# A change to a kernel

A Trainium2 kernel in raw Bass. Each change is traced through the code before it is run; then its result is given, and at the end why.

## The inputs

From the reference program:

~~~python
D_MODEL = 1024
BATCH = 1
SEQ = 512
DEPTH = 1
CTX_LEN = 256
GRID_W = 64
EPS = 1e-6
HEAD_DIM = 64
ROPE_THETA = 10000.0
ATT_HEADS = 8
ATT_KV_HEADS = 2
ATT_GROUP = ATT_HEADS // ATT_KV_HEADS
WINDOW = 128
ATT_BLOCK = 128
ATT_Q_W = ATT_HEADS * HEAD_DIM
ATT_KV_W = ATT_KV_HEADS * HEAD_DIM
SSM_HEADS = 8
SSM_HEAD_DIM = 64
SSM_INNER = SSM_HEADS * SSM_HEAD_DIM
SSM_GROUPS = 2
SSM_STATE = 64
SSM_CONV = 3
SSM_CHUNK = 128
SSM_BC_W = SSM_GROUPS * SSM_STATE
SSM_XBC_W = SSM_INNER + 2 * SSM_BC_W
DT_MIN = 0.001
DT_MAX = 0.1
FNET_GROUPS = 8
FNET_GROUP_DIM = 64
FNET_WIDTH = FNET_GROUPS * FNET_GROUP_DIM
SCONV_WIDTH = 512
SCONV_K = 3
N_BRANCHES = 4
BRANCH_W = 512
IN_SIZES = (ATT_Q_W, ATT_KV_W, ATT_KV_W, SSM_INNER, SSM_XBC_W, 2 * SSM_HEADS, FNET_WIDTH, 3 * SCONV_WIDTH)
IN_PROJ_W = sum(IN_SIZES)
N_EXPERTS = 32
N_EXPERT_GROUPS = 8
EXPERTS_PER_GROUP = N_EXPERTS // N_EXPERT_GROUPS
TOP_K = 2
D_EXPERT = 512
EXPERT_BLOCK = 128
~~~

The reference program's inputs, by name, type and shape:

~~~text
x: float32 [1, 512, 1024]
c: float32 [1, 1024]
ctx: float32 [1, 256, 1024]
c_ctx: float32 [1024]
norm1_w: float32 [1, 1024]
norm2_w: float32 [1, 1024]
w_ada: float32 [1, 1024, 6144]
b_ada: float32 [1, 6144]
w_in: float32 [1, 1024, 4112]
attn_sink: float32 [1, 8]
ssm_conv_w: float32 [1, 3, 768]
ssm_conv_b: float32 [1, 768]
ssm_dt_bias: float32 [1, 2, 8]
ssm_a_log: float32 [1, 2, 8]
ssm_d: float32 [1, 8]
ssm_norm_w: float32 [1, 512]
sconv_w: float32 [1, 3, 512]
w_gate: float32 [1, 1024, 4096]
b_gate: float32 [1, 4096]
w_branch: float32 [1, 4, 512, 1024]
w_o: float32 [1, 1024, 1024]
w_router: float32 [1024, 32]
router_bias: float32 [32]
moe_w1: float32 [1, 32, 1024, 512]
moe_w3: float32 [1, 32, 1024, 512]
moe_w2: float32 [1, 32, 512, 1024]
final_norm_w: float32 [1024]
~~~

## The kernel

This version passes the check below. Parts that the changes do not touch are left out, as marked.

~~~python
from contextlib import ExitStack
import numpy as np
import concourse.bass as bass
from concourse import mybir
F32 = mybir.dt.float32
FR = mybir.dt.float32r
I32 = mybir.dt.int32
U32 = mybir.dt.uint32
ALU = mybir.AluOpType
ACT = mybir.ActivationFunctionType
AX = mybir.AxisListType
P = 128
D, KD = 1024, 8
S, NCH = 512, 4
SC, NCC = 256, 2
EPS = 1e-6
NEG = -1.0e30
HD = 64
NE, NG, EPG = 32, 8, 4
BLK = 128
SLOTS = 3
MAXH = 2 * S // (BLK // 2 + 1)
MAXU = SLOTS * MAXH
UNIT = 4096
TILE = 1024
RING, HI_RING = 5, 3
ROUNDS = MAXU // SLOTS
HALF = BLK // 2
NTAB = 2 * (MAXU + 4)
UM = 3 * NTAB
UM_N = UM + 3
VD = P + 16
C_ID, C_LE, C_GE, C_LT, C_GT, C_ONE, C_PERM, C_BD, C_MASK = 0, 128, 256, 384, 512, 640, 768, 896, 1152
C_N = C_MASK + 7 * 128
Q_G1, Q_G2, Q_GF, Q_BADA, Q_BG, Q_CW, Q_CB, Q_SW, Q_SN, Q_C, Q_EPS, Q_EPS4, Q_ZERO, Q_IOTA, Q_DUMP, Q_DST = (
    0, 8, 16, 24, 72, 104, 122, 128, 140, 144, 160, 161, 162, 163, 164, 165)
Q_N = 173
R_DTB, R_ALOG, R_D, R_SINK, R_RB, R_IE, R_IG, R_IB, R_IH = 0, 16, 32, 40, 48, 80, 112, 120, 248
R_N = 376
MIX_ORDER = (3, 2, 0, 1)
def timeline():
    t = [("mr", 0), ("mr", 1), ("ssq",), ("mr", 2), ("ssqc",), ("mr", 3), ("mod", 0)]
    t += [("v",), ("vc",), ("dt",)]
    macc = 0
    def tile(*jobs):
        nonlocal t, macc
        t += [*jobs, ("macc", macc)]
        if macc > 4 and macc % 4 == 1:
            t += [("mod", macc // 4)]
        macc += 1
    for m in range(6):
        tile(("xbc", m), ("xbcc", m))
    tile(("k",), ("kc",))
    for m in range(4):
        tile(("fu", m), *([("rot", 0)] if m == 0 else []))
    t += [("dec",)]
    for m in range(4):
        tile(("q", m), *([("rot", m)] if m else []))
    for m in range(4):
        tile(("cg", m), *([("rot", 4)] if m == 0 else []))
        tile(("sx", m))
        tile(("bg", m))
    for i in range(4):
        tile(("zk", i))
    t += [("macc", 31)] + [("z", c) for c in range(NCH)]
    t += [("xtr", c) for c in (4, 5, 0, 1, 2, 3)] + [("btr", 0), ("btr", 1), ("mod", 8)]
    att_step = 0
    def attention():
        nonlocal att_step
        h, att_step = att_step, att_step + 1
        even = h % 2 == 0
        return ([("O", h // 2 - 2)] * (even and h >= 4) + [("T", h - 2)] * (2 <= h < 34) + [("S", h // 2)] * (even and h < 32))
    t += [("V", 0), ("V", 1), ("F", 0)] + attention() + [("V", 2), ("F", 1)] + attention()
    t += [("V", 3), ("F", 2)] + attention() + [("F", 3)] + attention()
    ssm = [("st", d, k) for k in range(5) for d in range(2)]
    for c in range(NCH):
        for g in range(2):
            ssm += [("G", c, g), ("seg", c, g, 0), ("seg", c, g, 1), ("yoff", c, g), ("y", c, g)]
    ssm += [("ynorm",)] + [None] * 3 + [("ytr", c) for c in range(NCH)]
    point = 0
    def side():
        nonlocal point
        point += 1
        if point % 2 == 1 and att_step < 35:
            return attention()
        if ssm and (point % 2 == 0 or point % 4 == 3 or len(ssm) < 5):
            return [x for x in [ssm.pop(0)] if x]
        return []
    for i, n in enumerate(MIX_ORDER):
        if i == 3:
            t += [x for x in ssm if x]
            ssm = []
        for d in range(8):
            t += [("gate", n, d)] + side() + side() + [("proj", n, d)] + side() + side()
    for d in range(8):
        t += [("wo", d)] + ([("sw",)] if d == 1 else []) + ([("rtk", d - 2)] if d > 1 else [])
    t += [("rtk", 6), ("ssq2",), ("rtk", 7), ("rt",)] + [("h2tr", c) for c in range(NCH)] + [("cnt",), ("bexp",), ("tab",)]
    return t
def tile_of(s):
    k = s[0]
    if k in ("xbc", "xbcc"):
        return "xbc", s[1]
    if k in ("k", "kc"):
        return (k[0],)
    if k in ("fu", "q", "cg", "sx", "bg", "zk", "gate", "wo", "macc"):
        return s
    if k == "proj":
        return "branch", s[1], s[2] // 2
    return None
def is_split(x):
    return x[0] not in ("macc", "branch")
def tile_order():
    steps, order, first, last = timeline(), [], {}, {}
    for i, s in enumerate(steps):
        x = tile_of(s)
        if x is not None:
            if x not in last:
                order.append(x)
                first[x] = i
            last[x] = s
    cut = [x for x in order if is_split(x)]
    need = dict(first)
    for i, x in enumerate(cut):
        need[x] = first[cut[i - 2]] - 0.5 if i > 1 else 0
    soonest = len(steps)
    for x in reversed(order):
        if x[0] != "macc":
            soonest = need[x] = min(need[x], soonest)
    return sorted(order, key=lambda x: need[x]), last
ROT3 = {"xbc", "xbcc", "k", "kc", "v", "vc", "fu", "q", "rot", "cg", "sx", "bg", "wo"}
def bank_plan(steps):
    used, plan, rot = {}, {}, 0
    for s in steps:
        k = s[0]
        if k in ROT3:
            b = rot % 3
            rot += 1
        elif k in ("gate", "proj", "O"):
            b = ("gate", "proj", "O").index(k)
        elif k == "S":
            b = 3
        elif k == "sw":
            b = 5
        elif k == "h2tr":
            b = 3 + s[1] % 2 * 2
        elif k in ("V", "T"):
            b = 5
        elif k in ("xtr", "btr", "F", "ytr"):
            b = 3 + s[1] % 2 * 4
        elif k in ("G", "y") and s[1] >= 2:
            b = 3
        elif k == "seg" and s[1] >= 2 and s[3]:
            b = 5
        elif k == "ssq2" or s == ("mod", 0):
            b = 0
        elif k == "ssqc":
            b = 1
        elif k == "ssq":
            b = 3
        elif k in ("ynorm", "macc", "zk", "rtk", "dt"):
            continue
        elif k == "mr":
            b = 4 + s[1]
        elif k == "z":
            b = 3 + s[1]
        elif k == "rt":
            b = 7
        elif k == "cnt":
            b = 2
        elif k == "tab":
            b = 2
        else:
            b = 7
        used[b] = used.get(b, 0) + 1
        plan[s] = (b, used[b])
        if k == "S" and len(head(2 * s[1])[3]) > 4:
            used[2] = used.get(2, 0) + 1
            plan["S5", s[1]] = (2, used[2])
    return plan
def head(h):
    blk, g, j = h // 8, h % 2, h // 2 % 4
    if blk == 0:
        return blk, g, j, [0, 1, 4, 5], 3 * P
    keys = [4, 5] + [c for c in (blk - 1, blk, blk + 1) if c < NCH]
    return blk, g, j, keys, 0
def hd_index(h):
    return h % 2 * 4 + h // 2 % 4
def chunk_cols(c):
    return c * P if c < NCH else S + 2 + (c - NCH) * P
class Tally:
    def __init__(self, eng):
        self.eng, self.count, self.last = eng, {}, None
    def __call__(self, sem, value=None):
        n = self.count.get(sem.name, 0) + 1 if value is None else value
        self.count[sem.name] = n
        self.last = (sem, n)
        return sem, 1
    def settle(self):
        if self.last:
            self.eng.wait_ge(*self.last)
            self.last = None
def build(nc, xT, ctxT, adaw, stream, consts, cossin, dft, cols, rows, wv, wrt, umap, wa, wb, w2, h2d, ybuf, outT):
    ctx = ExitStack()
    BASE = 16512
    def at(name, off, shape, dt=F32):
        return nc.alloc_sbuf_tensor_at(name, shape, dt, offset=BASE + off)
    ring = at("ring", 0, [P, RING, TILE])
    ring_lo = at("ring_lo", 0, [P, RING, TILE], FR)
    ring_hi = at("ring_hi", RING * TILE * 4, [P, HI_RING, TILE], FR)
    Hhi = at("Hhi", 32768, [P, KD, S], FR)
    Hlo = at("Hlo", 177344, [P, KD, S], FR)
    ada = [at(f"ada{i}", o, [P, UNIT]) for i, o in enumerate((32768, 73728, 90112, 177344))]
    modrow = at("modrow", 110784, [2, 4, S])
    ada_ring = at("ada_ring", 149696, [P, 2, TILE])
    Hx = at("Hx", 141504, [P, KD, S])
    hcx = at("hcx", 157888, [P, KD, SC])
    hchi = at("hchi", 118976, [P, KD, SC], FR)
    hclo = at("hclo", 49152, [P, KD, SC], FR)
    mhi = at("mhi", 110784, [P, KD, S], FR)
    mlo = at("mlo", 49152, [P, KD, S], FR)
    dftm = at("dftm", 49152, [P, 2, NCH, S])
    merged = at("merged", 49152, [P, KD, S])
    sq = at("sq", 49152, [P, 12, S])
    ropet = at("ropet", 65536, [P, 4, S])
    V = at("V", 65536, [P, 2, NCH * 256])
    E = at("E", 65536, [P, 2, S])
    Am = at("Am", 65536 + 4096, [P, 2, S])
    pads = at("pads", 73728, [P, 2, 772])
    acc = at("acc", 73728 + 6176, [P, 2, 772])
    th = at("th", 73728 + 12352, [P, 2, 772])
    sc = at("sc", 73728, [P, 3, 640])
    gth = at("gth", 73728 + 10240, [P, S])
    xdd = at("xdd", 73728 + 12288, [P, S])
    ytmp = at("ytmp", 73728 + 14336, [P, 3, 256])
    amx = at("amx", 73728 + 17408, [P, 32, 8])
    xbcT = at("xbcT", 92288, [P, 6, 770])
    prevS = at("prevS", 92288, [P, 2, NCH, 256])
    tmpS = at("tmpS", 92288 + 8192, [P, 2, 256])
    Gm = at("Gm", 92288 + 10240, [P, 2, P])
    uT = at("uT", 110784, [P, NCH, S])
    attT = at("attT", 118976, [P, 4, S])
    qT = at("qT", 127168, [P, 4, S])
    dts = at("dts", 127168, [P, 8, 96])
    WV = at("WV", 130240, [P, KD, VD])
    ssmT = at("ssmT", 127168, [P, 4, S])
    kT = at("kT", 135360, [P, S])
    kcT = at("kcT", 137408, [P, SC])
    vt = at("vt", 138432, [P, 6, P])
    scT = at("scT", 141504, [P, 4, S])
    zs = at("zs", 149696, [P, NCH, S])
    xs = at("xs", 157888, [P, 6, S])
    btm = at("btm", 157888 + 12288, [P, 6, P])
    cs = at("cs", 173248, [P, 2, S])
    xd = at("xd", 173248, [P, 2, S])
    H = at("H", 177344, [P, KD, S])
    CT = at("CT", 193728, [P, C_N])
    o = 193728 + C_N * 4
    def up(n):
        return (n + 31) // 32 * 32
    QC = at("QC", o, [P, Q_N]); o += up(Q_N * 4)
    RW = at("RW", o, [P, R_N]); o += up(R_N * 4)
    rsx = at("rsx", o, [P, S]); macc = [at("macc0", o, [P, S]), at("macc1", 170176, [P, S])]; mtmp = at("mtmp", o, [P, S]); o += up(2048)
    mods = at("mods", o, [P, 48, 2]); o += up(384)
    A1 = at("A1", o, [P, KD, 2]); o += up(64)
    half = at("half", o, [P, 56]); o += up(224)
    sil = at("sil", o, [P, 16]); o += up(64)
    dtv = at("dtv", o, [P, 6, 16]); o += up(384)
    dta = at("dta", o, [P, 6, 16]); o += up(384)
    ea = at("ea", o, [P, 16]); o += up(64)
    dec = at("dec", o, [P, 6, 48]); o += up(1152)
    wdd = at("wdd", o, [P, 6, 16]); o += up(384)
    cds = at("cds", o, [P, 6, 2, 4]); o += up(192)
    sqw = at("sqw", o, [P, 1]); o += 32
    yst = at("yst", o, [P, 12]); o += up(64)
    rsc = at("rsc", o, [P, SC])
    PT = [at("PT0", 73728 + 7680, [P, 640]), at("PT1", o, [P, 640])]; o += 2560
    assert o <= 229368 - BASE, o
    ering = at("ering", 0, [P, SLOTS, 3, UNIT])
    sqs = at("sqs", 32768, [P, KD, S])
    hA = at("hA", 81920, [P, KD, S])
    h2t = at("h2t", 114688, [P, NCH, D])
    m0 = SLOTS * 3 * UNIT * 4
    WR = at("WR", m0, [P, KD, NE]); m0 += 1024
    um = at("um", m0, [P, UM_N]); m0 += up(UM_N * 4)
    ru = at("ru", m0, [P, 2]); m0 += 32
    vrow = at("vrow", m0, [P, 2, NTAB]); m0 += up(2 * NTAB * 4)
    swk = at("swk", m0, [P, KD, NE]); g16 = at("g16", m0, [P, 4, NCH, 16]); m0 += 1024
    swv = at("swv", m0, [P, NE]); m0 += 128
    rst = at("rst", m0, [P, 2, NCH]); m0 += 32
    lg = at("lg", m0, [P, NCH, NE]); m0 += 512
    both = at("both", m0, [P, 2, NCH, NE]); sel = at("sel", m0, [P, NCH, NE]); m0 += 512
    selm = at("selm", m0, [P, NCH, NE]); m0 += 512
    oh = at("oh", m0, [P, 2, NCH, NE]); m0 += 1024
    asg = at("asg", m0, [P, NCH, NE]); m0 += 512
    w32 = at("w32", m0, [P, NCH, NE]); m0 += 512
    w32b = at("w32b", m0, [P, NCH, NE]); m0 += 512
    g8 = at("g8", m0, [P, 6, NCH, 8]); m0 += 768
    sml = at("sml", m0, [P, 16, NCH]); m0 += 256
    cnt = at("cnt", m0, [P, 4, NE]); m0 += 512
    ucat = at("ucat", m0, [P, 4, 2 * NE]); m0 += 1024
    slotf = at("slotf", m0, [P, 2, NCH]); m0 += 32
    wts = at("wts", m0, [P, 2, NCH]); m0 += 32
    bex = at("bex", m0, [P, 2 * NE]); m0 += 256
    bec = at("bec", m0, [P, 2]); m0 += 32
    brow = at("brow", m0, [1, P], I32); m0 += 512
    nbk = at("nbk", m0, [1, 2], I32); m0 += 32
    bpf = at("bpf", m0, [P, 4, 8]); m0 += 128
    bpi = at("bpi", m0, [P, 2, 8], I32); m0 += 64
    tabd = at("tabd", m0, [P, NTAB], U32); m0 += up(NTAB * 4)
    tabt = at("tabt", m0, [P, NTAB], U32); m0 += up(NTAB * 4)
    idx = at("idx", m0, [P, 4], U32); m0 += 32
    xr = [at(f"xr{h}", m0 + 2048 * h, [P, S]) for h in range(2)]; m0 += 4096
    pa = at("pa", m0, [P, NCH + 1, NE])
    onep = at("onep", m0 + 2048, [P, 8, BLK]); oneb = at("oneb", m0 + 6144, [P, 8, NTAB])
    xs_ = [at(f"xs_{h}", m0 + 2048 * h, [P, S]) for h in range(2)]; m0 += 4096
    ysb = [at(f"ysb{h}", m0 + 2048 * h, [P, S]) for h in range(2)]; m0 += 4096
    sg = [at(f"sg{h}", m0 + 1024 * h, [P, S // 2]) for h in range(2)]; m0 += 2048
    at_ = [at(f"at_{h}", m0 + 1024 * h, [P, S // 2]) for h in range(2)]; m0 += 2048
    assert m0 <= 177344, m0
    gat = at("gat", 0, [P, 2, NCH, D])
    fin = at("fin", 32768, [P, NCH, D])
    sq3 = at("sq3", 49152, [P, KD, S])
    x2 = at("x2", 98304, [P, KD, S])
    rs2 = at("rs2", 114688, [P, S])
    psum = ctx.enter_context(nc.psum_tensor("psum", [P, 8, 512], F32))
    def bk(b, n=1):
        return psum[:, b:b + n, :].rearrange("p b n -> p (b n)")
    steps = timeline()
    plan = bank_plan(steps)
    full = [ctx.enter_context(nc.semaphore(f"bank_full{i}")) for i in range(8)]
    empty = [ctx.enter_context(nc.semaphore(f"bank_read{i}")) for i in range(8)]
    def sem(name):
        return ctx.enter_context(nc.semaphore(name))
    x_in, c_in, const_in, cs_in, dft_in, small_in = map(sem, "x_in c_in const_in cs_in dft_in small_in".split())
    tile_in = [sem(f"tile_in{i}") for i in range(RING)]
    ada_tile = [sem(f"ada_tile{i}") for i in range(2)]
    ada_in = [sem(f"ada_in{i}") for i in range(4)]
    hi_ready, lo_ready, hhi_ready, hlo_ready, zk_done, mhi_ready, mlo_ready = map(
        sem, "hi_ready lo_ready hhi_ready hlo_ready zk_done mhi_ready mlo_ready".split())
    wv_in, macc_ready, sum_ready = sem("wv_in"), sem("macc_ready"), sem("sum_ready")
    x_again, wr_in, um_in = sem("x_again"), sem("wr_in"), sem("um_in")
    dve_c, act_c, pool_c = sem("dve_chain"), sem("act_chain"), sem("pool_chain")
    sq_ready, silu_e, sil_ready = map(sem, "sq_ready silu_e sil_ready".split())
    hm_ready, h_ready, padz = map(sem, "hm_ready h_ready padz".split())
    conv_done, tanh_done, xbc_ready, rope_ready = map(sem, "conv_done tanh_done xbc_ready rope_ready".split())
    dt_abs, dt_exp, dta_ready, ea_ready, wdd_ready, cds_ready = map(sem, "dt_abs dt_exp dta_ready ea_ready wdd_ready cds_ready".split())
    z_tanh, sc_ready = sem("z_tanh"), sem("sc_ready")
    smax_ready, exp_done, prob_ready = sem("smax_ready"), sem("exp_done"), sem("prob_ready")
    xdd_ready, am_ready, xd_ready = map(sem, "xdd_ready am_ready xd_ready".split())
    m_ready, gm_ready, y_done, ysq_done, ystd, ynorm_done = map(sem, "m_ready gm_ready y_done ysq_done ystd ynorm_done".split())
    gate_done, merge_done = sem("gate_done"), sem("merge_done")
    xt_full, xs_ready, h_full, sig_ready, a1_done, act_ready = [
        [sem(f"{name}{h}") for h in range(2)] for name in "xt_full xs_ready h_full sig_ready a1_done act_ready".split()]
    at_full, at_ready, y_full, y_read, y_out, xr_in = [
        [sem(f"{name}{h}") for h in range(2)] for name in "at_full at_ready y_full y_read y_out xr_in".split()]
    w13_free, xr_zero, idx_used, gathers_out, rows_home = map(sem, "w13_free xr_zero idx_used gathers_out rows_home".split())
    idx_ready = [sem(f"idx_ready{q}") for q in range(4)]
    w_in = [[sem(f"w_in{j}_{k}") for k in range(3)] for j in range(SLOTS)]
    gat_in, h2_out, tab_ready = [sem(f"gat_in{c}") for c in range(NCH)], sem("h2_out"), sem("tab_ready")
    fin_ready, fT_full, x2_ready, sq3_ready, ssq3_full, std3, out_ready, out_done, lg_ready, slot_ready = map(
        sem, "fin_ready fT_full x2_ready sq3_ready ssq3_full std3 out_ready out_done lg_ready slot_ready".split())
    sq2_ready, ha_ready, sum2_ready, half_ready = map(sem, "sq2_ready ha_ready sum2_ready half_ready".split())
    sq7_ready, swk_ready, rst_ready = map(sem, "sq7_ready swk_ready rst_ready".split())
    rexp, asg_ready, pa_ready, bex_ready, oneb_ready, route_done = map(
        sem, "rexp asg_ready pa_ready bex_ready oneb_ready route_done".split())
    order, last_use = tile_order()
    raw_index = {}
    for x in order:
        same = sum((y[0] == "macc") == (x[0] == "macc") for y in raw_index)
        raw_index[x] = same
    split_tiles = [x for x in order if is_split(x)]
    split_index = {x: i for i, x in enumerate(split_tiles)}
    split_at = {}
    for s_ in timeline():
        x_ = tile_of(s_)
        if x_ in split_index and x_ not in [tile_of(q_) for q_ in split_at]:
            if split_index[x_] + 2 < len(split_tiles):
                split_at[s_] = split_index[x_] + 2
    def place(x):
        return ada_ring[:, raw_index[x] % 2, :] if x[0] == "macc" else ring[:, raw_index[x] % RING, :]
    def hi_place(x):
        return ring_hi[:, split_index[x] % HI_RING, :]
    def lo_place(x):
        return ring_lo[:, raw_index[x] % RING, :]
    def arrived(eng, x):
        n = 2 if x[0] == "macc" else RING
        i = raw_index[x]
        eng.wait_ge((ada_tile if x[0] == "macc" else tile_in)[i % n], 16 * (i // n + 1))
    def released(eng, x):
        s = last_use[x]
        if s[0] == "macc":
            eng.wait_ge(macc_ready, s[1] + 1)
        elif s[0] == "zk" and s[1] < 3:
            eng.wait_ge(zk_done, s[1] + 1)
        else:
            job_full(eng, ("z", 3) if s[0] == "zk" else s)
    def job_full(eng, s):
        b, n = plan[s]
        eng.wait_ge(full[b], n)
    def job_read(eng, s):
        b, n = plan[s]
        eng.wait_ge(empty[b], n)
    def claim(eng, s):
        b, n = plan[s]
        if n > 1:
            eng.wait_ge(empty[b], n - 1)
        return b
# ... lines 408 to 413 left out
    def _(sp):
# ... lines 415 to 425 left out
        for i, x in enumerate(order):
            ada_side = x[0] == "macc"
            before, n = rings[ada_side], 2 if ada_side else RING
            if len(before) >= n:
                released(sp, before[-n])
            elif ada_side:
# ... lines 432 to 435 left out
            sp.dma_start(place(x), stream[i]).then_inc((ada_tile if ada_side else tile_in)[j], 16)
            if x == ("wo", 2):
                job_full(sp, ("gate", MIX_ORDER[-1], 7))
                job_full(sp, ("proj", MIX_ORDER[-1], 7))
                sp.dma_start(WR[:, :, :], wrt).then_inc(wr_in, 16)
                sp.dma_start(um[:, :], umap).then_inc(um_in, 16)
# ... lines 442 to 480 left out
    def _(pe):
        def mm(out, lhsT, rhs, start, stop):
            return nc.tensor.matmul(out, lhsT, rhs, start=start, stop=stop)
        ID = CT[:, C_ID:C_ID + P]
        def three(out, w_hi, w_lo, h_hi, h_lo, start, stop):
            mm(out, w_hi, h_hi, start, False)
            mm(out, w_hi, h_lo, False, False)
            return mm(out, w_lo, h_hi, False, stop)
        def to_columns(u):
            job_read(pe, ("mr", u))
            if u == 0:
                pe.wait_ge(const_in, 16)
            for j in range(4):
                o = (4 * u + j) * 2
                ins = mm(bk(0)[:, o:o + 2], modrow[:, u, j * P:j * P + P], CT[0:2, C_ID:C_ID + 2], True, True)
            return ins
        def split_there(x):
            pe.wait_ge(hi_ready, split_index[x] + 1)
            pe.wait_ge(lo_ready, split_index[x] + 1)
        def project(s, cols, x, ctx_side):
            b = claim(pe, s)
            hi, lo = hi_place(x), lo_place(x)
            h_hi, h_lo = (hchi, hclo) if ctx_side else (Hhi, Hlo)
            for k in range(KD):
                ins = three(bk(b)[:, 0:cols], hi[:, k * P:k * P + P], lo[:, k * P:k * P + P], h_hi[:, k, :], h_lo[:, k, :],
                            k == 0, k == KD - 1)
            return ins.then_inc(full[b], 1)
        for s in steps:
            k0 = s[0]
            if k0 in ("ssq", "ssqc"):
# ... lines 511 to 519 left out
                ins.then_inc(full[b], 1)
            elif k0 == "mod" and s[1]:
                b = claim(pe, s)
                pe.wait_ge(macc_ready, 4 * s[1])
# ... lines 524 to 629 left out
            elif k0 == "G":
# ... lines 631 to 633 left out
                mm(bk(b)[:, 0:P], xbcT[g * 64:g * 64 + 64, 4, o:o + P], xbcT[g * 64:g * 64 + 64, 5, o:o + P],
                   True, True).then_inc(full[b], 1)
            elif k0 == "seg":
                c, g, d = s[1:]
                b = claim(pe, s)
# ... lines 639 to 687 left out
            elif k0 == "T":
                h = s[1]
                b = claim(pe, s)
                pe.wait_ge(prob_ready, h + 1)
                if h % 2 and ("S5", (h + 1) // 2) in plan:
                    job_read(pe, ("S5", (h + 1) // 2))
                for i in range(len(head(h)[3])):
                    ins = nc.tensor.transpose(bk(b, 2)[:, i * P:i * P + P], sc[:, h % 3, i * P:i * P + P], ID)
                ins.then_inc(full[b], 1)
            elif k0 == "O":
# ... lines 698 to 703 left out
                for i, c in enumerate(keys):
                    for g in range(2):
                        ins = mm(bk(b)[g * 64:g * 64 + 64, 0:P], vt[:, c, g * 64:g * 64 + 64], PT[g][:, i * P:i * P + P],
                                 i == 0, i == len(keys) - 1)
                ins.then_inc(full[b], 1)
            elif k0 == "gate":
                split_there(s)
                project(s, S, s, False)
            elif k0 == "proj":
# ... lines 713 to 716 left out
                if d % 2 == 0:
                    arrived(pe, tile_of(s))
                src = {3: scT, 2: uT, 0: attT, 1: ssmT}[n]
                for k in range(4):
                    o = k * 256 + d % 2 * P
                    ins = mm(bk(b), place(tile_of(s))[:, o:o + P], src[:, k, :], k == 0, k == 3)
                ins.then_inc(full[b], 1)
            elif k0 == "wo":
                d = s[1]
                b = claim(pe, s)
                split_there(s)
                hi, lo = hi_place(s), lo_place(s)
                for k in range(KD):
                    if d == 0:
                        pe.wait_ge(mhi_ready, k + 1)
                        pe.wait_ge(mlo_ready, k + 1)
                    ins = three(bk(b), hi[:, k * P:k * P + P], lo[:, k * P:k * P + P], mhi[:, k, :], mlo[:, k, :],
                                k == 0, k == KD - 1)
                ins.then_inc(full[b], 1)
# ... lines 736 to 743 left out
            elif k0 == "sw":
                b = claim(pe, s)
                pe.wait_ge(swk_ready, 1)
                for k in range(KD):
                    ins = mm(bk(b)[:, 0:NE], CT[:, C_ONE:C_ONE + P], swk[:, k, :], k == 0, k == KD - 1)
                ins.then_inc(full[b], 1)
            elif k0 == "rtk":
# ... lines 751 to 787 left out
        XT, HB, AT, YB = [bk(0), bk(1)], [bk(2), bk(3)], [bk(4), bk(5)], [bk(6), bk(7)]
        def tokens_in(h, count):
            pe.wait_ge(xr_in[h], 16 * count)
            for q in range(4):
                ins = nc.tensor.transpose(XT[h][:, q * P:q * P + P], xr[h][:, q * P:q * P + P], ID)
            ins.then_inc(xt_full[h], 1)
        def up_and_gate(h, j, count, arrived_at):
            pe.wait_ge(xs_ready[h], count)
            for k in range(KD):
                if k % 4 == 0:
                    pe.wait_ge(w_in[j][k // 4], arrived_at)
                o = k % 4 * P + k // 4 * HALF
                for c in range(2):
                    w = (k % 4 * 2 + c) * S
                    ins = mm(HB[h][c * HALF:c * HALF + HALF, :], xs_[h][:, o:o + HALF], ering[:, j, k // 4, w:w + S],
                             k == 0, k == KD - 1)
            ins.then_inc(h_full[h], 1)
        def act_turn(h, count):
            pe.wait_ge(act_ready[h], count)
            for q in range(2):
                ins = nc.tensor.transpose(AT[h][:, q * P:q * P + P], sg[h][:, q * P:q * P + P], ID)
            ins.then_inc(at_full[h], 1)
        def down(h, j, count, arrived_at):
# ... lines 811 to 813 left out
            for f in range(4):
                o = f % 2 * P + f // 2 * HALF
                for c in range(2):
                    w = f * D + c * S
                    ins = mm(YB[h][c * HALF:c * HALF + HALF, :], at_[h][:, o:o + HALF], ering[:, j, 2, w:w + S],
                             f == 0, f == 3)
                    if h == 0 and f + c == 0:
                        ins.then_inc(w13_free, 1)
            ins.then_inc(y_full[h], 1)
# ... lines 823 to 865 left out
    def _(act):
        t = Tally(act)
        def A(out, in_, f, **kw):
            return nc.scalar.activation(out, in_, f, **kw)
# ... lines 870 to 878 left out
        def split_hi(i):
            x = split_tiles[i]
            arrived(act, x)
            if i >= HI_RING:
                released(act, split_tiles[i - HI_RING])
            A(hi_place(x), place(x), ACT.Copy).then_inc(*t(hi_ready))
            t.settle()
        for s in steps:
# ... lines 887 to 911 left out
            elif k0 in ("xbc", "xbcc"):
                m = s[1]
                b, _n = plan[s]
                if k0 == "xbc" and m >= 2:
                    act.wait_ge(conv_done, m - 1)
                if s == ("xbc", 0):
# ... lines 918 to 991 left out
            elif k0 == "S":
                for h in (2 * s[1], 2 * s[1] + 1):
                    t.settle()
                    W = len(head(h)[3]) * P
# ... lines 996 to 1000 left out
            elif k0 == "T":
                h = s[1]
                b, _n = plan[s]
                W = len(head(h)[3]) * P
# ... lines 1005 to 1009 left out
                A(PT[h % 2][:, 0:W], bk(b, 2)[:, 0:W], ACT.Copy).then_inc(*t(empty[b], plan[s][1]))
            elif k0 == "seg":
                c, g, d = s[1:]
                b, _n = plan[s]
# ... lines 1014 to 1026 left out
            elif k0 == "gate":
                n, d = s[1:]
                b, _n = plan[s]
                job_full(act, s)
                i = MIX_ORDER.index(n) * 8 + d
                if i:
                    job_read(act, ("proj", MIX_ORDER[(i - 1) // 8], (i - 1) % 8))
                else:
                    job_read(act, ("z", 3))
                    act.wait_ge(half_ready, 1)
                A(gth[:, :], bk(b), ACT.Tanh, scale=0.5, bias=half[:, n * 8 + d:n * 8 + d + 1]).then_inc(*t(empty[b], plan[s][1]))
            elif k0 == "proj" and s[1] == MIX_ORDER[-1]:
                k = s[2]
                act.wait_ge(merge_done, 3 * KD + k + 1)
                A(mhi[:, k, :], merged[:, k, :], ACT.Copy).then_inc(*t(mhi_ready))
            elif k0 == "wo":
                d = s[1]
                job_read(act, s)
# ... lines 1045 to 1067 left out
        HB, AT, YB = [bk(2), bk(3)], [bk(4), bk(5)], [bk(6), bk(7)]
        def sigma(h, count):
            act.wait_ge(h_full[h], count)
            A(sg[h][:, :], HB[h][:, 0:S // 2], ACT.Sigmoid).then_inc(sig_ready[h], 1)
        def act_columns(h, count):
            act.wait_ge(at_full[h], count)
            A(at_[h][:, :], AT[h][:, 0:S // 2], ACT.Copy).then_inc(at_ready[h], 1)
        def rows_out(h, count, full_at):
            act.wait_ge(y_full[h], full_at)
            act.wait_ge(y_out[h], 16 * count)
            A(ysb[h][:, :], YB[h], ACT.Copy).then_inc(y_read[h], 1)
# ... lines 1079 to 1105 left out
    def _(v):
        t = Tally(v)
        V_ = nc.vector
        def link(ins):
            ins.then_inc(*t(dve_c))
            t.settle()
        def TT(out, a, b, op):
            return V_.tensor_tensor(out, a, b, op)
# ... lines 1114 to 1119 left out
        def merge_lo(k):
            v.wait_ge(mhi_ready, k + 1)
            TT(mlo[:, k, :], merged[:, k, :], mhi[:, k, :].bitcast(F32), ALU.subtract).then_inc(*t(mlo_ready))
        def split_lo(i):
            x = split_tiles[i]
            v.wait_ge(hi_ready, i + 1)
            TT(lo_place(x), place(x), hi_place(x).bitcast(F32), ALU.subtract).then_inc(*t(lo_ready))
            t.settle()
        def conv(x, w, a, n):
            link(V_.scalar_tensor_tensor(a, x[:, 1:1 + n], w[1], a, ALU.mult, ALU.add))
            return V_.scalar_tensor_tensor(a, x[:, 2:2 + n], w[2], a, ALU.mult, ALU.add)
        def xbc_finish(m):
            v.wait_ge(tanh_done, m + 1)
            V_.scalar_tensor_tensor(xbcT[:, m, :], th[:, m % 2, 0:770], 1.0, acc[:, m % 2, 0:770], ALU.add,
                                    ALU.mult).then_inc(*t(xbc_ready))
        def norm_probs(h):
            W = len(head(h)[3]) * P
            v.wait_ge(exp_done, 2 * h + 2)
            link(TT(amx[:, h, 4:5], amx[:, h, 2:3], amx[:, h, 3:4], ALU.add))
            link(V_.reciprocal(amx[:, h, 5:6], amx[:, h, 4:5]))
            V_.tensor_scalar(sc[:, h % 3, 0:W], sc[:, h % 3, 0:W], amx[:, h, 5:6], None, ALU.mult).then_inc(*t(prob_ready))
        def hb(ap, n):
            return ap.unsqueeze(2).to_broadcast([P, ap.shape[1], n])
# ... lines 1143 to 1151 left out
        for s in steps:
# ... lines 1153 to 1164 left out
            elif k0 == "sw":
                v.wait_ge(wr_in, 16)
                TT(swk[:, :, :], WR[:, :, :], hb(mods[:, 24:32, 0], NE), ALU.mult).then_inc(*t(swk_ready))
                job_full(v, s)
                V_.tensor_copy(swv[:, :], bk(b)[:, 0:NE]).then_inc(*t(empty[b], plan[s][1]))
            elif s == ("mod", 0):
                job_full(v, s)
# ... lines 1172 to 1193 left out
            elif k0 == "macc":
                j = s[1]
                if j >= 8 and j % 4 == 0:
                    job_full(v, ("mod", j // 4 - 1))
                acc_ = macc[(j // 4 + 1) % 2][:, :]
# ... lines 1199 to 1225 left out
            elif k0 == "dt":
                job_read(v, ("v",))
                job_read(v, ("vc",))
                T_ = [dts[:, i, :] for i in range(8)]
# ... lines 1230 to 1286 left out
            elif k0 == "S":
                p = s[1]
                keys, mo = head(2 * p)[3:]
                W = len(keys) * P
# ... lines 1291 to 1310 left out
            elif k0 == "T":
                h = s[1]
                for q in ([0, 1] if h == 0 else [h + 1, h + 2] if h % 2 and h < 31 else []):
                    norm_probs(q)
                    t.settle()
# ... lines 1316 to 1335 left out
            elif k0 == "G":
# ... lines 1337 to 1341 left out
                TT(Gm[:, 1, :], bk(b)[:, 0:P], CT[:, C_GE:C_GE + P], ALU.mult).then_inc(*t(empty[b], plan[s][1]))
            elif k0 == "seg":
                c, g, d = s[1:]
                job_read(v, ("G", c, g))
# ... lines 1346 to 1373 left out
            elif k0 == "ytr":
                c = s[1]
                job_full(v, s)
                TT(ssmT[:, :, c * P:c * P + P], bk(b).rearrange("p (m n) -> p m n", m=4),
                   hb(QC[:, Q_SN:Q_SN + 4], P), ALU.mult).then_inc(*t(empty[b], plan[s][1]))
            elif k0 == "proj":
                n, d = s[1:]
                job_full(v, s)
                job_read(v, ("gate", n, d))
                first = n == MIX_ORDER[0]
                V_.scalar_tensor_tensor(merged[:, d, :] if first else mtmp[:, :], gth[:, :], 1.0, bk(b), ALU.add,
                                        ALU.mult).then_inc(*t(empty[b], plan[s][1]))
                if first:
                    V_.memset(yst[:, 0:1], 0.0).then_inc(*t(merge_done))
                else:
                    job_read(v, s)
                    TT(merged[:, d, :], merged[:, d, :], mtmp[:, :], ALU.add).then_inc(*t(merge_done))
                if n == MIX_ORDER[-1] and d:
                    merge_lo(d - 1)
            elif k0 == "wo":
                d = s[1]
                if d == 0:
# ... lines 1396 to 1411 left out
            elif k0 == "rt":
                job_full(v, s)
                TT(lg[:, :, :], psum[:, 4:8, 0:NE], hb(rst[:, 1, :], NE), ALU.mult).then_inc(*t(empty[b], plan[s][1]))
                job_read(v, s)
                link(TT(lg[:, :, :], lg[:, :, :], swv[:, :].unsqueeze(1).to_broadcast([P, NCH, NE]), ALU.add))
                V_.tensor_scalar(lg[:, :, :].rearrange("p c n -> p (c n)"), lg[:, :, :].rearrange("p c n -> p (c n)"),
                                 -87.0, None, ALU.max).then_inc(*t(lg_ready))
# ... lines 1419 to 1422 left out
                p2 = sel[:, :, :].rearrange("p c (h t) -> p c h t", t=2)
                link(TT(g16[:, 0], p2[:, :, :, 0], p2[:, :, :, 1], ALU.max))
                link(TT(g16[:, 1], p2[:, :, :, 0], p2[:, :, :, 1], ALU.min))
                hi = g16[:, 0].rearrange("p c (g t) -> p c g t", t=2)
                lo = g16[:, 1].rearrange("p c (g t) -> p c g t", t=2)
                link(TT(g8[:, 0], hi[:, :, :, 0], hi[:, :, :, 1], ALU.max))
                link(TT(g8[:, 1], hi[:, :, :, 0], hi[:, :, :, 1], ALU.min))
# ... lines 1430 to 1432 left out
                def first_max(out, x, iota, tmp, sm):
                    n = x.shape[2]
                    link(V_.tensor_reduce(sm, x, AX.X, ALU.max))
                    link(TT(tmp, x, sm.unsqueeze(2).to_broadcast([P, NCH, n]), ALU.is_equal))
                    link(V_.scalar_tensor_tensor(tmp, tmp, -1000.0, iota.unsqueeze(1).to_broadcast([P, NCH, n]),
                                                 ALU.mult, ALU.add))
                    link(V_.tensor_reduce(sm, tmp, AX.X, ALU.min))
                    link(TT(out, tmp, sm.unsqueeze(2).to_broadcast([P, NCH, n]), ALU.is_equal))
# ... lines 1441 to 1444 left out
                def flat(x):
                    return x.rearrange("p c g -> p (c g)").unsqueeze(2).to_broadcast([P, NCH * 8, 4])
# ... lines 1447 to 1457 left out
            elif k0 == "cnt":
                job_full(v, s)
                C = cnt
# ... lines 1461 to 1480 left out
                def each(x):
                    return x.unsqueeze(1).to_broadcast([P, NCH, NE])
# ... lines 1483 to 1494 left out
                def over_experts(x):
                    link(TT(both[:, :, :, :], oh[:, :, :, :], x.unsqueeze(1).to_broadcast([P, 2, NCH, NE]), ALU.mult))
                    return both[:, :, :, :].rearrange("p k c n -> p (k c) n")
# ... lines 1498 to 1518 left out
                link(V_.tensor_scalar(tabd[:, :], bk(b)[:, 0:NTAB], QC[:, Q_DUMP:Q_DUMP + 1], None, ALU.add))
                V_.tensor_scalar(tabt[:, :], tabd[:, :], 4 * S + 2 * S - 1, None, ALU.bitwise_and).then_inc(*t(slot_ready))
        XT, HB = [bk(0), bk(1)], [bk(2), bk(3)]
        def token_columns(h, count):
            v.wait_ge(xt_full[h], count)
            TT(xs_[h][:, :].rearrange("p (q a n) -> p q a n", q=4, a=2), XT[h].rearrange("p (q a n) -> p q a n", q=4, a=2),
               mods[:, 24:32, 0].rearrange("p (a q) -> p q a", q=4).unsqueeze(3).to_broadcast([P, 4, 2, HALF]),
               ALU.add).then_inc(xs_ready[h], 1)
        def silu_times(h, count):
            v.wait_ge(sig_ready[h], count)
            TT(sg[h][:, :], sg[h][:, :], HB[h][:, 0:S // 2], ALU.mult).then_inc(a1_done[h], 1)
            v.wait_ge(a1_done[h], count)
            TT(sg[h][:, :], sg[h][:, :], HB[h][:, S // 2:S], ALU.mult).then_inc(act_ready[h], 1)
        token_columns(0, 1)
        silu_times(0, 1)
        token_columns(1, 1)
        token_columns(0, 2)
        v.wait_ge(route_done, 3)
        nh = v.value_load(nbk[0:1, 0:1], min_val=0, max_val=MAXU)
        n = v.value_load(nbk[0:1, 1:2], min_val=1, max_val=MAXU)
        with v.Fori(0, ROUNDS) as i:
            for j in range(SLOTS):
                u = i * SLOTS + j
                if j == 0:
                    with v.If(i < nh):
                        silu_times(1, i + 1)
                        token_columns(1, i + 2)
                with v.If(u + 1 < n):
                    silu_times(0, u + 2)
                    token_columns(0, u + 3)
        for c in range(NCH):
            v.wait_ge(gat_in[c], 16)
            link(V_.tensor_scalar(fin[:, c, :], gat[:, 0, c, :], wts[:, 0, c:c + 1], None, ALU.mult))
            V_.scalar_tensor_tensor(fin[:, c, :], gat[:, 1, c, :], wts[:, 1, c:c + 1], fin[:, c, :], ALU.mult,
                                    ALU.add).then_inc(fin_ready, 1)
        for k in range(KD):
            v.wait_ge(fT_full, k + 1)
            V_.scalar_tensor_tensor(x2[:, k, :], bk(k % 2), mods[:, 40 + k, 0:1], H[:, k, :], ALU.mult,
                                    ALU.add).then_inc(x2_ready, 1)
        v.wait_ge(std3, 1)
        link(V_.reciprocal(rs2[:, :], rs2[:, :]))
        for k in range(KD):
            if k == 0:
                v.wait_ge(sq3_ready, KD)
            V_.scalar_tensor_tensor(x2[:, k, :], x2[:, k, :], QC[:, Q_GF + k:Q_GF + k + 1], rs2[:, :], ALU.mult,
                                    ALU.mult).then_inc(out_ready, 1)
    @block.gpsimd
    def _(g_):
        t = Tally(g_)
        G_ = nc.gpsimd
        def hb(ap, n):
            return ap.unsqueeze(2).to_broadcast([P, ap.shape[1], n])
        seg_i = 0
        for s in steps:
            k0 = s[0]
            t.settle()
            if k0 == "st":
                d, k = s[1:]
                c = st_chunk[d][k]
                if s == ("st", 0, 0):
                    g_.wait_ge(wdd_ready, 1)
                    job_read(g_, ("z", 3))
                else:
                    job_full(g_, st_prev[s])
                job_read(g_, ("xtr", c))
                G_.tensor_tensor(xdd[:, :].rearrange("p (h n) -> p h n", h=8),
                                 xs[:, c, :].rearrange("p (h n) -> p h n", h=8),
                                 hb(wdd[:, c, d * 8:d * 8 + 8], HD), ALU.mult).then_inc(*t(xdd_ready))
            elif k0 == "seg":
                c, g, d = s[1:]
                if (c, g) == (0, 0):
                    job_full(g_, ("F", 3))
                    g_.wait_ge(rope_ready, 5)
                else:
                    job_full(g_, ("seg", (2 * c + g - 1) // 2, (2 * c + g - 1) % 2, d))
                m = C_LE if d == 0 else C_GE
                G_.tensor_tensor(Am[:, d, :].rearrange("p (h n) -> p h n", h=4),
                                 CT[:, m:m + P].unsqueeze(1).to_broadcast([P, 4, P]),
                                 hb(dta[:, c, d * 8 + g * 4:d * 8 + g * 4 + 4], P), ALU.mult).then_inc(*t(am_ready))
                if g == 0:
                    if c:
                        job_full(g_, ("y", c - 1, 1))
                    G_.tensor_tensor(xd[:, d, :].rearrange("p (h n) -> p h n", h=8),
                                     xs[:, c, :].rearrange("p (h n) -> p h n", h=8),
                                     hb(dtv[:, c, d * 8:d * 8 + 8], HD), ALU.mult).then_inc(*t(xd_ready))
        g_.wait_ge(merge_done, 32)
        for h in range(2):
            G_.memset(xr[h][:, :], 0.0).then_inc(*t(xr_zero))
        t.settle()
        token_half = h2d.rearrange("s (a n) -> (s a) n", a=2)
        row_half = ybuf.rearrange("s (a n) -> (s a) n", a=2)
        def gather_at(h, at_rows):
            g_.sem_inc(idx_used, 1)
            G_.indirect_dma_start(out=xr[h][:, :], out_offset=None, in_=token_half,
                                  in_offset=bass.IndirectOffsetOnAxis(ap=at_rows, axis=0),
                                  bounds_check=2 * S - 1, oob_is_err=False).then_inc(xr_in[h], 16)
        def gather(h, col, count):
            G_.tensor_copy(idx[:, h:h + 1], tabt[:, col]).then_inc(idx_ready[h], 1)
            g_.wait_ge(idx_ready[h], count - 1)
            gather_at(h, idx[:, h:h + 1])
        def scatter(h, rows_):
            g_.sem_inc(idx_used, 1)
            G_.indirect_dma_start(out=row_half, in_=rows_[:, :], in_offset=None,
                                  out_offset=bass.IndirectOffsetOnAxis(ap=idx[:, 2 + h:3 + h], axis=0),
                                  bounds_check=4 * S - 1, oob_is_err=False).then_inc(y_out[h], 16)
        def rows_home_at(h, col, count):
            g_.wait_ge(y_read[h], count)
            G_.tensor_copy(idx[:, 2 + h:3 + h], tabd[:, col]).then_inc(idx_ready[2 + h], 1)
            g_.wait_ge(idx_ready[2 + h], count)
            scatter(h, ysb[h])
        for h in range(2):
            G_.tensor_copy(idx[:, 2 + h:3 + h], QC[:, Q_DUMP:Q_DUMP + 1]).then_inc(idx_ready[2 + h], 1)
            g_.wait_ge(idx_ready[2 + h], 1)
            scatter(h, xr[h])
        for h in range(2):
            g_.wait_ge(y_out[h], 16)
        g_.wait_ge(slot_ready, 1)
        g_.wait_ge(h2_out, 16 * NCH)
        for h in range(2):
            gather_at(h, tabt[:, h:h + 1])
        g_.sem_inc(gathers_out, 1)
        for h in range(2):
            g_.wait_ge(xt_full[h], 1)
            gather(h, (slice(2, 3), slice(2 * SLOTS + 1, 2 * SLOTS + 2))[h], 2)
        g_.wait_ge(xt_full[0], 2)
        gather(0, slice(4, 5), 3)
        g_.wait_ge(route_done, 3)
        nh = g_.value_load(nbk[0:1, 0:1], min_val=0, max_val=MAXU)
        n = g_.value_load(nbk[0:1, 1:2], min_val=1, max_val=MAXU)
        with g_.Fori(0, ROUNDS) as i:
            for j in range(SLOTS):
                u = i * SLOTS + j
                with g_.If(u < n):
                    if j == 0:
                        with g_.If(i < nh):
                            g_.wait_ge(xt_full[1], i + 2)
                            gather(1, bass.ds(i * (2 * SLOTS) + 4 * SLOTS + 1, 1), i + 3)
                    with g_.If(u + 1 < n):
                        g_.wait_ge(xt_full[0], u + 3)
                        gather(0, bass.ds(u * 2 + 6, 1), u + 4)
                    if j == 0:
                        with g_.If(i < nh):
                            rows_home_at(1, bass.ds(i * (2 * SLOTS) + 1, 1), i + 2)
                    rows_home_at(0, bass.ds(u * 2, 1), u + 2)
    ctx.close()
def constants():
    p, f = np.arange(P)[:, None], np.arange(P)[None, :]
    perm = np.zeros((P, P))
    for m in range(P):
        if m % HD < HD // 2:
            perm[m + HD // 2, m] = -1.0
        else:
            perm[m - HD // 2, m] = 1.0
    same = p // HD == f // HD
    w = 2 * np.pi * ((p % HD) * (f % HD) % HD) / HD
    prev = np.where(f >= p, 0.0, NEG)
    nxt = np.where(f <= p, 0.0, NEG)
    z = np.zeros((P, P))
    pack = [np.eye(P), p <= f, p >= f, p < f, p > f, np.ones((P, P)), perm, same * np.cos(w), same * np.sin(w),
            z, z, prev, z, nxt, z, z]
    consts = np.concatenate([np.asarray(x, np.float32) for x in pack], axis=1)
    t = np.arange(S)
    ang = 2 * np.pi * (t[:, None] * t[None, :] % S) / S
    nrm = 1.0 / np.sqrt(S * HD)
    dft = np.stack([np.cos(ang) * nrm, -np.sin(ang) * nrm]).astype(np.float32)
    dft = np.ascontiguousarray(dft.reshape(2, NCH, P, S).transpose(2, 0, 1, 3))
    pairs = HD // 4
    inv = np.float32(10000.0) ** (-np.arange(pairs, dtype=np.float32) / np.float32(pairs))
    row, col = (t // 64).astype(np.float32), (t % 64).astype(np.float32)
    a = np.concatenate([row[:, None] * inv, col[:, None] * inv], axis=1).astype(np.float32).T
    a = a[np.arange(P) % 32]
    cossin = np.ascontiguousarray(np.stack([np.cos(a), np.sin(a)], axis=1).astype(np.float32))
    return consts, cossin, dft
def kernel(**inputs):
# ... lines 1693 to 1697 left out
    def chan(x, n):
        return x.reshape(n, P, -1).transpose(1, 0, 2)
# ... lines 1700 to 1705 left out
    in_tiles = {"xbc": xbc, "k": k, "fu": fu, "q": q, "z": z}
    wo, wg = a["w_o"][0], a["w_gate"][0]
    def units(w):
        n = w.shape[1] // S
        return w.reshape(KD, P, n, S).transpose(2, 1, 0, 3).reshape(n, P, UNIT)
    ada = units(a["w_ada"][0])
    def tile(x):
# ... lines 1713 to 1722 left out
        if kind == "gate":
            w, m = wg, x[1] * KD + x[2]
        elif kind == "wo":
            w, m = wo, x[1]
        elif kind in ("bg", "cg", "sx"):
            w, m = su, ("bg", "cg", "sx").index(kind) * 4 + x[1]
        else:
            w, m = in_tiles[kind], x[1] if len(x) > 1 else 0
        return chan(w[:, m * P:m * P + P], KD).reshape(P, TILE)
    stream = _np.stack([tile(x) for x in tile_order()[0]])
    def col(x):
        return x.reshape(-1, P).T
# ... lines 1735 to 1749 left out
        _np.zeros((P, 1), _np.float32), _np.arange(P, dtype=_np.float32)[:, None],
# ... lines 1751 to 1764 left out
    aps = {k[3:]: nc.dram_tensor(k, list(v.shape), _mybir.dt.from_np(v.dtype), kind="ExternalInput").ap()
           for k, v in ins.items()}
    aps["ybuf"] = nc.dram_tensor("expert_rows", [2 * S, D], _mybir.dt.float32, kind="Internal").ap()
    aps["h2d"] = nc.dram_tensor("token_rows", [S, D], _mybir.dt.float32, kind="Internal").ap()
    aps["outT"] = nc.dram_tensor("outT", [P, KD, S], _mybir.dt.float32, kind="ExternalOutput").ap()
# ... lines 1770 to 1774 left out
~~~

## The check

Each version is built for the chip and then run in the instruction-level simulator with its race detector on. The run must end, and the outputs must be finite and agree with the reference within bounds. A version can fail by a data race, a semaphore race, a deadlock, NaN or inf, wrong values, a read of memory that it has not written, or a refusal by the build. The simulator fills memory that was never written with NaN and refuses most reads of bytes that still belong to an earlier tile.

## Change 1, to the kernel above

~~~diff
--- before.py
+++ after.py
@@ -37,7 +37,7 @@
 Q_N = 173
 R_DTB, R_ALOG, R_D, R_SINK, R_RB, R_IE, R_IG, R_IB, R_IH = 0, 16, 32, 40, 48, 80, 112, 120, 248
 R_N = 376
-MIX_ORDER = (3, 2, 0, 1)
+MIX_ORDER = (3, 2, 1, 0)
 def timeline():
     t = [("mr", 0), ("mr", 1), ("ssq",), ("mr", 2), ("ssqc",), ("mr", 3), ("mod", 0)]
     t += [("v",), ("vc",), ("dt",)]
@@ -81,15 +81,17 @@
     def side():
         nonlocal point
         point += 1
-        if point % 2 == 1 and att_step < 35:
-            return attention()
-        if ssm and (point % 2 == 0 or point % 4 == 3 or len(ssm) < 5):
-            return [x for x in [ssm.pop(0)] if x]
-        return []
+        out = [ssm.pop(0)] if ssm else []
+        if att_step < 35 and (point % 5 == 1 if point <= 64 else point % 3):
+            out += attention()
+        return [x for x in out if x]
     for i, n in enumerate(MIX_ORDER):
-        if i == 3:
+        if i == 2:
             t += [x for x in ssm if x]
             ssm = []
+        if i == 3:
+            while att_step < 35:
+                t += attention()
         for d in range(8):
             t += [("gate", n, d)] + side() + side() + [("proj", n, d)] + side() + side()
     for d in range(8):
@@ -147,10 +149,6 @@
             b = 5
         elif k in ("xtr", "btr", "F", "ytr"):
             b = 3 + s[1] % 2 * 4
-        elif k in ("G", "y") and s[1] >= 2:
-            b = 3
-        elif k == "seg" and s[1] >= 2 and s[3]:
-            b = 5
         elif k == "ssq2" or s == ("mod", 0):
             b = 0
         elif k == "ssqc":
@@ -216,7 +214,7 @@
     hcx = at("hcx", 157888, [P, KD, SC])
     hchi = at("hchi", 118976, [P, KD, SC], FR)
     hclo = at("hclo", 49152, [P, KD, SC], FR)
-    mhi = at("mhi", 110784, [P, KD, S], FR)
+    mhi = at("mhi", 149696, [P, KD, S], FR)
     mlo = at("mlo", 49152, [P, KD, S], FR)
     dftm = at("dftm", 49152, [P, 2, NCH, S])
     merged = at("merged", 49152, [P, KD, S])
@@ -242,7 +240,7 @@
     qT = at("qT", 127168, [P, 4, S])
     dts = at("dts", 127168, [P, 8, 96])
     WV = at("WV", 130240, [P, KD, VD])
-    ssmT = at("ssmT", 127168, [P, 4, S])
+    ssmT = at("ssmT", 157888, [P, 4, S])
     kT = at("kT", 135360, [P, S])
     kcT = at("kcT", 137408, [P, SC])
     vt = at("vt", 138432, [P, 6, P])
@@ -284,8 +282,8 @@
     um = at("um", m0, [P, UM_N]); m0 += up(UM_N * 4)
     ru = at("ru", m0, [P, 2]); m0 += 32
     vrow = at("vrow", m0, [P, 2, NTAB]); m0 += up(2 * NTAB * 4)
-    swk = at("swk", m0, [P, KD, NE]); g16 = at("g16", m0, [P, 4, NCH, 16]); m0 += 1024
-    swv = at("swv", m0, [P, NE]); m0 += 128
+    swk = at("swk", 98304, [P, KD, NE]); g16 = at("g16", m0, [P, 4, NCH, 16]); m0 += 1024
+    swv = at("swv", 99328, [P, NE])
     rst = at("rst", m0, [P, 2, NCH]); m0 += 32
     lg = at("lg", m0, [P, NCH, NE]); m0 += 512
     both = at("both", m0, [P, 2, NCH, NE]); sel = at("sel", m0, [P, NCH, NE]); m0 += 512
~~~

### Trace

1. The diff, hunk by hunk.
 - `MIX_ORDER` becomes (3, 2, 1, 0), so the branch that reads `attT` is mixed last and the one that reads `ssmT` third.
 - `side()` pops one `ssm` job per call and adds attention at chosen points. The ssm flush moves to i == 2, and attention is drained at i == 3.
 - `bank_plan` loses the bank 3 and bank 5 cases for late `G`, `y` and `seg`, which now fall to bank 7.
 - `mhi` moves from 110784 to 149696.
 - `ssmT` moves from 127168 to 157888.
 - `swk` moves to 98304 and `swv` to 99328. `m0` no longer grows by 128 for `swv`, so every buffer from `rst` on slides down by 128 bytes.

2. Timeline counts. The ssm list has 10 `st`, 4·2·5 = 40 chunk jobs, `ynorm`, three `None` and 4 `ytr`, which makes 58.
 - Each branch makes 8·4 = 32 calls of `side()`, so the list is empty at point 58, inside the second branch. The flush at i == 2 adds nothing, and `ssmT` is complete before branch 1 is projected.
 - Attention: 4 steps come before the mix. Points 1, 6, ..., 61 give 13, total 17. Points 65 to 96 leave out 11 multiples of 3, giving 21 chances for the 18 that remain. `att_step` reaches 35 before i == 3.
 - The last call is h = 34 and emits `("O", 15)`. All of `attT` is queued before branch 0. No job is lost or repeated.

3. Does moving all `G`, `seg`, `y` to bank 7 create a cycle? `plan` counts uses in step order, and `claim` waits only for the previous use of that bank to be read. The compute engines walk the same `steps`, so a `claim` wait points to an earlier job. Bank 7 also serves odd `F`, `xtr` and `ytr`, under the same counter. During the mix bank 3 then belongs to `S` and even `ytr`, and `T` keeps banks 5 and 6. Parts of the `seg` and `y` bodies are left out; the printed bank rules show no cycle.

4. `ssmT` at 157888 covers 157888 to 166080, which is `xs[:, 0]` to `xs[:, 3]` (`xs` runs to 170176). Does a reader of `xs` survive until `ytr`? GpSimd reads `xs` for `xdd` and `xd`, whose products feed `st` and `y`. `ytr` comes after `ynorm`, and DVE writes only after `job_full(v, s)`. The last `xd` is consumed by the matmuls that come before. Printed lines give no reader after that; left-out `y` lines may read `xs` too, but they come before the norm. No fault appears here.

5. `mhi` at 149696 has 8·512·4 = 16384 bytes and ends at 166080. It covers `zs` (149696 to 157888) and the new `ssmT`.
 - ACT writes `mhi[:, k, :]` after `act.wait_ge(merge_done, 3 * KD + k + 1)`. For k = 0 that is 25, so DVE has merged `("proj", 0, 0)`, whose `full` came from a PE matmul issued after all of `("proj", 1, 7)`. The Trainium skill says that matmuls complete in program order, so `ssmT` has been read.
 - `zs` feeds the normed rows that `ytr` transposed, earlier still. The old tenants of the range are therefore finished.

6. What later buffers lie in 149696 to 166080? The routing area starts at m0 = 3·3·4096·4 = 147456.
 - `WR` ends at 148480. MAXH = 1024 // 65 = 15, MAXU = 45, NTAB = 98, UM_N = 297, so `um` takes 1216 and ends at 149696. It abuts `mhi` exactly, so the `wo` 2 DMAs into `WR` and `um` stay clear.
 - `ru` ends at 149728, `vrow` at 150528, `g16` at 151552, `rst` at 151584, `lg` at 152096, `sel` at 152608, `selm` 153120, `oh` 154144, `asg` 154656, `w32` 155168, `w32b` 155680, `g8` 156448, `sml` 156704, `cnt` 157216, `ucat` 158240.
 - `slotf` 158272, `wts` 158304, `bex` 158560, `bec` 158592, `brow` 159104, `nbk` 159136, `bpf` 159264, `bpi` 159328, `tabd` 159744, `tabt` 160160, `idx` 160192.
 - `xr[0]` is 160192 to 162240 and `xr[1]` is 162240 to 164288.

7. `mhi[:, 5]` is 159936 to 161984, `mhi[:, 6]` is 161984 to 164032, `mhi[:, 7]` is 164032 to 166080. Both `xr` buffers lie on slices 5, 6 and 7. Who first writes `xr`, and when? GpSimd: `g_.wait_ge(merge_done, 32)`, then `G_.memset(xr[h][:, :], 0.0)`.
 - `merge_done` counts 8 per branch, so 32 is reached at the merge of `("proj", 0, 7)`.
 - ACT waits for that same value, 3·8 + 7 + 1 = 32, before it writes `mhi[:, 7, :]`. That write and the memset of `xr[1]` share 164032 to 164288, and nothing orders the two engines.

8. Could a later wait protect the PE reads? `wo` 0 waits `mhi_ready` up to 8 and reads every `mhi[:, k, :]`; `wo` 1 to 7 read them again. GpSimd waits for no `full` of a `wo` job before the memsets. Its `settle` calls only wait on its own chain. DVE's `merge_lo` also reads `mhi[:, 6]` and `mhi[:, 7]` around then. The GpSimd block is printed in full, and its one gate is `merge_done` at 32. The question stays open in the bad sense: these accesses are unordered.

9. Was the old layout hit by the same memset? There `mhi` was at 110784 to 127168, and `xr` near 160320 lay on `xs`, finished by then. The hazard comes from the new address alone.
 - GpSimd's next work adds to it: the `idx[:, 2 + h:3 + h]` copies at 160160 to 160192 also fall in `mhi[:, 5]`, with `wo` still ahead.

10. `swk` and `swv` at 98304 to 99456 lie on dead `prevS` and later under `ering` slot 2, piece 0 (98304 to 114688). `swv` is read at `rt`. The wait before the slot 2 weight load is in left-out lines, so this is undecided and not used.

11. Weighing: timeline, banks, and the old tenants of `mhi` and `ssmT` close. The `xr` memsets against ACT's write of `mhi[:, 7]`, DVE's read of it and PE's `wo` reads of it are unordered on every schedule, since only `merge_done` 32 precedes both sides. Zeroed slices would also give wrong values, but the detector should meet the unordered access first. No semaphore is changed, and the printed build rules are kept. The forecast is a data race over `xr` and `mhi`.

Verdict before the run: it fails with a data race (chance of passing: 4 in 100).

### Result

The version read memory that it had not written, or went out of bounds.

~~~text
RuntimeError: Attempt to read data for sbuf tensor mhi_64 (id: 21) accessed memory that's potentially conflicting with
  - xr0_158 (line 204, 
~~~

## Trying a fix

Steps 7 and 8 found it: `mhi_64` is read after the `xr0_158` memset, gated by `merge_done` alone, took its bytes; the message is cut there. The memsets need `("wo", 7)` full. `swv`, left open in step 10, likely meets the slot 2 load before `rt`; move it clear.

~~~diff
--- before.py
+++ after.py
@@ -284,5 +284,4 @@
     vrow = at("vrow", m0, [P, 2, NTAB]); m0 += up(2 * NTAB * 4)
     swk = at("swk", 98304, [P, KD, NE]); g16 = at("g16", m0, [P, 4, NCH, 16]); m0 += 1024
-    swv = at("swv", 99328, [P, NE])
     rst = at("rst", m0, [P, 2, NCH]); m0 += 32
     lg = at("lg", m0, [P, NCH, NE]); m0 += 512
@@ -315,4 +314,5 @@
     sg = [at(f"sg{h}", m0 + 1024 * h, [P, S // 2]) for h in range(2)]; m0 += 2048
     at_ = [at(f"at_{h}", m0 + 1024 * h, [P, S // 2]) for h in range(2)]; m0 += 2048
+    swv = at("swv", m0, [P, NE]); m0 += 128
     assert m0 <= 177344, m0
     gat = at("gat", 0, [P, 2, NCH, D])
@@ -1600,5 +1600,5 @@
                                      xs[:, c, :].rearrange("p (h n) -> p h n", h=8),
                                      hb(dtv[:, c, d * 8:d * 8 + 8], HD), ALU.mult).then_inc(*t(xd_ready))
-        g_.wait_ge(merge_done, 32)
+        job_full(g_, ("wo", 7))
         for h in range(2):
             G_.memset(xr[h][:, :], 0.0).then_inc(*t(xr_zero))
~~~

`wo` 0 waits for all eight `mhi_ready` and `mlo_ready` counts, so the last matmul of `wo` 7 follows every write and read of `mhi`. No printed wait before it needs GpSimd's later work, so no cycle shows. `swv` takes 176576 to 176704, under 177344, above `at_` and on `xd`, which is dead by `sw`. The remaining risk is a left-out early write of `ru` or `vrow`, or another wait in the SP lines. Chance of passing: 77 in 100.

The patched version passed the check.

The run confirms that holding the memsets until `("wo", 7)` is full removes the refused read; the patched version was not run on a chip. This hunk cures the fault. It gives up the overlap of the `xr` memsets and the first scatters with the `wo` jobs. The `swv` hunk guesses at left-out lines, and no run tested it alone, so neither its need nor a fault at 99328 is proven.

## Why change 1 failed

The deciding rule comes from the check: the simulator refuses most reads through the old name after a later tensor has taken the bytes. Before the change `mhi` ended at 127168, and the `xr` buffers lay on `xs`, already finished. A chip could be harmed likewise (not run): where a memset lands after ACT's write of those slices and before a `wo` read of them, zeros enter the output projection.

The trace in hindsight. Steps 6 to 8 reached the cause, and their addresses recount correctly. The miss is in step 11: "the detector should meet the unordered access first". It assumed that unordered accesses are reported as a race, without weighing the other rule stated under the check.

`wo` 1 to 7 read `mhi[:, 5]` and `mhi[:, 6]` after `merge_done` has reached 32, and the memset needs only that count. A read under the old name after that write was all but sure, and it is such a read that the simulator refuses.

Step 7 led with ACT's write of `mhi[:, 7]` against `xr[1]`, where the read of the slices under `xr[0]` decides. That overlap, 164032 to 164288, is real, and the repair orders it as well. Step 10 left `swk` and `swv` undecided. The patched version keeps `swk` at 98304 and moves `swv`, so its run does not settle whether `swv` could have stayed.

To carry over. When a buffer moves, list every later tensor over its new bytes and check that its writes are ordered, directly or through other waits, after every read and write of those bytes under the old name, not only after the old buffer's last producer. Where a read under the old name follows that write, weigh the refused read before a reported race.
